# A change to a kernel

A Trainium2 kernel in Tile. Each change is traced through the code before it is run; then its result is given, and at the end why.

## The inputs

From the reference program:

~~~python
D_MODEL = 1024
BATCH = 1
SEQ = 256
DEPTH = 2
DEC_BATCH = 8
DEC_SEQ = 8
PAST_LEN = 2048
PAGE_SIZE = 128
N_POOL_GROUPS = 4
POOL_WINDOWS = (2, 4, 8, 16)
POOL_WIDTH = D_MODEL
POOL_GROUP_DIM = POOL_WIDTH // N_POOL_GROUPS
POOL_BUF = max(POOL_WINDOWS) - 1
CONV_WIDTH = D_MODEL
CONV_KERNEL = 31
CONV_BUF = CONV_KERNEL - 1
N_MEM = 256
XATTN_HEADS = 4
XATTN_HEAD_DIM = D_MODEL // XATTN_HEADS
XATTN_WIDTH = XATTN_HEADS * XATTN_HEAD_DIM
N_BRANCHES = 3
D_FF = 2816
EPS = 1e-6
IN_COLS = POOL_WIDTH + 2 * CONV_WIDTH + XATTN_WIDTH + N_BRANCHES * D_MODEL
kernel_name = "hybrid_pool_conv_xattn_macaron_decoder_step"
_drawn_inputs = setup_inputs
def setup_inputs(seed: int = 0) -> dict:
    key = jax.random.key(seed)
    ks = jax.random.split(key, 32)
    f32 = jnp.float32
    def nrm(k, shape, scale):
        return jax.random.normal(k, shape, f32) * scale
    def gain(k, shape):
        return 1.0 + 0.05 * jax.random.normal(k, shape, f32)
    return {
        "x_prompt": nrm(ks[0], (BATCH, SEQ, D_MODEL), 1.0),
        "x_sample": nrm(ks[1], (DEC_BATCH, DEC_SEQ, D_MODEL), 1.0),
        "mem_prompt": nrm(ks[2], (BATCH, N_MEM, D_MODEL), 1.0),
        "state_pool": nrm(ks[3], (DEPTH, DEC_BATCH, POOL_BUF, POOL_WIDTH), 1.0),
        "state_conv": nrm(ks[4], (DEPTH, DEC_BATCH, CONV_BUF, CONV_WIDTH), 0.5),
        "cache_mem_k": nrm(ks[5], (DEPTH, DEC_BATCH, N_MEM, XATTN_HEADS, XATTN_HEAD_DIM), 1.0),
        "cache_mem_v": nrm(ks[6], (DEPTH, DEC_BATCH, N_MEM, XATTN_HEADS, XATTN_HEAD_DIM), 1.0),
        "ffn1_norm": gain(ks[7], (DEPTH, D_MODEL)),
        "ffn1_w_gu": nrm(ks[8], (DEPTH, D_MODEL, 2 * D_FF), D_MODEL ** -0.5),
        "ffn1_w_down": nrm(ks[9], (DEPTH, D_FF, D_MODEL), D_FF ** -0.5),
        "mix_norm": gain(ks[10], (DEPTH, D_MODEL)),
        "w_in": nrm(ks[11], (DEPTH, D_MODEL, IN_COLS), D_MODEL ** -0.5),
        "mem_norm": gain(ks[12], (DEPTH, D_MODEL)),
        "w_mem_kv": nrm(ks[13], (DEPTH, D_MODEL, 2 * XATTN_WIDTH), D_MODEL ** -0.5),
        "w_pool": nrm(ks[14], (DEPTH, N_POOL_GROUPS, POOL_GROUP_DIM, POOL_GROUP_DIM), POOL_GROUP_DIM ** -0.5),
        "pool_scale": 0.5 + 0.1 * jax.random.normal(ks[15], (DEPTH, POOL_WIDTH), f32),
        "w_dw": nrm(ks[16], (DEPTH, CONV_KERNEL, CONV_WIDTH), CONV_KERNEL ** -0.5),
        "b_dw": nrm(ks[17], (DEPTH, CONV_WIDTH), 0.02),
        "conv_ln_g": gain(ks[18], (DEPTH, CONV_WIDTH)),
        "conv_ln_b": nrm(ks[19], (DEPTH, CONV_WIDTH), 0.02),
        "w_pw": nrm(ks[20], (DEPTH, CONV_WIDTH, D_MODEL), CONV_WIDTH ** -0.5),
        "w_out": nrm(ks[21], (DEPTH, D_MODEL, D_MODEL), D_MODEL ** -0.5),
        "ffn2_norm": gain(ks[22], (DEPTH, D_MODEL)),
        "ffn2_w_gu": nrm(ks[23], (DEPTH, D_MODEL, 2 * D_FF), D_MODEL ** -0.5),
        "ffn2_w_down": nrm(ks[24], (DEPTH, D_FF, D_MODEL), D_FF ** -0.5),
        "final_norm": gain(ks[25], (D_MODEL,)),
    }
def setup_inputs(seed=0):
    import zlib
    import numpy as np
    out = dict(_drawn_inputs(seed))
    spreads = {}
    factors = {'b_dw': 2.994, 'conv_ln_b': 6.845}
    for name, (base, spread) in spreads.items():
        noise = np.random.default_rng([zlib.crc32(name.encode()), seed]).standard_normal(out[name].shape)
        drawn = base * np.exp(spread * noise) if base else spread * noise
        out[name] = __import__('jax').numpy.asarray(drawn.astype(out[name].dtype))
    for name, factor in factors.items():
        out[name] = (out[name] * factor).astype(out[name].dtype)
    return out
~~~

## The kernel

This version passes the check below. Parts that the changes do not touch are left out, as marked.

~~~python
from contextlib import ExitStack
import concourse.bass as bass
import concourse.tile as tile
from concourse import mybir
from concourse._compat import with_exitstack
F32 = mybir.dt.float32
F32R = mybir.dt.float32r
I32 = mybir.dt.int32
AF = mybir.ActivationFunctionType
ALU = mybir.AluOpType
AX = mybir.AxisListType
L = 2
P = 128
KB = 8
TP = 256
TS = 64
T = TP + TS
NJ = 22
NM = 256
POOLW = (2, 4, 8, 16)
CB = 30
PB = 15
TAPS = 31
ZW = CB + T + CB * 8
UW = PB + T + PB * 8
EPS = 1e-6
NRAW = 4
NW = 4
LA = 3
NBIG = 8
C_LEAD = 24
RC = 3.0
RN = 6.0
RS = 2.0
RP = 2
C_G1, C_GM, C_G2, C_GK, C_PS, C_BD, C_LG, C_LB, C_WD = 0, 8, 16, 24, 32, 40, 48, 56, 64
C_LAYER = 64 + TAPS * 8
C_GF = L * C_LAYER
C_CNT = C_GF + 8
C_ID = C_CNT + 64
C_ALL = C_ID + P
LP = (2 * NJ * 24 + 720) // 16
MP = NJ * 24 // 16
def stream_plan():
# ... lines 45 to 47 left out
    for l in range(L):
# ... lines 49 to 56 left out
        for g in range(4):
            nb += 32 + (4 if g else 0)
            at.setdefault((nb + C_LEAD) // 16, []).extend([("k", l, 2 * g), ("k", l, 2 * g + 1)])
        for b in range(1, 8, 2):
            nb += 16 + (4 if b == 1 else 0)
            at.setdefault((nb + C_LEAD) // 16, []).extend([("v", l, b - 1), ("v", l, b)])
        nb += 64 + 64 + 64
# ... lines 64 to 66 left out
    for n, c in enumerate(seq):
        items += at.get(n, [])
        items.append(("w", c))
    return items, seq
@with_exitstack
def trunk_kernel(
    ctx: ExitStack,
    tc: tile.TileContext,
    x_in: bass.AP,
# ... lines 76 to 80 left out
    sc_in: bass.AP,
    c_in: bass.AP,
    y_out: bass.AP,
    po_out: bass.AP,
    co_out: bass.AP,
    mk_out: bass.AP,
    mv_out: bass.AP,
):
    nc = tc.nc
    const = ctx.enter_context(tc.tile_pool(name="const", bufs=1))
    rawp = ctx.enter_context(tc.tile_pool(name="raw", bufs=NRAW))
    wp = ctx.enter_context(tc.tile_pool(name="w", bufs=NW))
    big = ctx.enter_context(tc.tile_pool(name="big", bufs=NBIG))
    tp = ctx.enter_context(tc.tile_pool(name="tmp", bufs=2))
    ps = ctx.enter_context(tc.tile_pool(name="ps", bufs=1, space=bass.MemoryType.PSUM))
    uid = [0]
    clk = {"pe": 0.0, "dve": 0.0, "pool": 0.0}
    class Timed:
        def __init__(self, engine, key, per, fixed):
            self.engine, self.key, self.per, self.fixed = engine, key, per, fixed
        def __getattr__(self, name):
            op = getattr(self.engine, name)
            def issue(*args, **kw):
                out = kw["out"] if "out" in kw else args[0]
                clk[self.key] += (self.fixed + self.per * out.free_size()) * 1e-3
                return op(*args, **kw)
            return issue
    dve = Timed(nc.vector, "dve", 1.04, 70.0)
    pool = Timed(nc.gpsimd, "pool", 2.2, 80.0)
    def nm(s):
        uid[0] += 1
        return f"{s}_{uid[0]}"
    def bigt(shape, dt, s):
        return big.tile([P] + shape, dt, name=nm(s), tag="big")
    def t320(s):
        return tp.tile([P, T], F32, name=nm(s), tag="t320", bufs=7)
    def psum(tag, bufs):
        return ps.tile([P, 512], F32, name=nm(tag), tag=tag, bufs=bufs)
    def pmm():
        return psum("mm", 3)
    wide = [0]
    def pwide():
        wide[0] += 1
        return pmm() if wide[0] % 5 in (1, 2, 3) else psum("cv", 2)
    def pst():
        return psum("st", 2)
    cst = const.tile([P, C_ALL], F32, name="cst")
    x = const.tile([P, KB, T], F32, name="x")
    nc.scalar.dma_start(cst[:, :8], c_in[:, :8])
    onesr = const.tile([P, P], F32R, name="ones")
    pool.memset(onesr[:, :].bitcast(F32), 1.0 / 1024.0)
    ones = onesr[:, :].bitcast(F32)
    ident = cst[:, C_ID:C_ID + P]
    kt = const.tile([P, KB, NM], F32, name="kt")
    rmem = const.tile([P, NM], F32, name="rmem")
    rmcol = const.tile([P, 2], F32, name="rmcol")
    def ccol(l, off, i):
        c = l * C_LAYER + off + i
        return cst[:, c:c + 1]
    items, seq = stream_plan()
    class Stream:
        def __init__(self):
            self.pos = 0
            self.live = 0
            self.raw = {}
            self.units = {}
            self.nsplit = 0
            self.nunits = 2 * len(seq)
            self.blk = 0
            self.tick = -1
            self.share = False
        def issue(self):
            while self.pos < len(items) and self.live < NRAW:
                it = items[self.pos]
                t = rawp.tile([P, 2048], F32, name=nm("raw"), tag="raw")
# ... lines 156 to 175 left out
        def piece(self, *it):
            assert it in self.raw, it
            return self.raw[it]
        def done(self, *it):
            del self.raw[it]
            self.live -= 1
            self.issue()
        def split(self, u):
            c, half = seq[u // 2], u % 2
            raw = self.piece("w", c)[:, half * 1024:half * 1024 + 1024]
            hi = wp.tile([P, 1024], F32R, name=nm("whi"), tag="whi")
            lo = wp.tile([P, 1024], F32R, name=nm("wlo"), tag="wlo")
            if self.share and u % 2 == 0:
                nc.scalar.copy(hi[:, :], raw)
                nc.scalar.mul(lo[:, :], raw, -1.0)
                nc.gpsimd.dma_start(lo[:, :], w_in[c][:, half * 1024:half * 1024 + 1024], accum_op=ALU.add)
            else:
                n = 512 if u == 0 else 1024
                for e in range(0, 1024, n):
                    h, r = hi[:, e:e + n], raw[:, e:e + n]
                    nc.scalar.copy(h, r)
                    dve.tensor_tensor(out=lo[:, e:e + n], in0=r, in1=h.bitcast(F32), op=ALU.subtract)
            self.units[u] = (hi, lo)
            if half == 1:
                self.done("w", c)
        def unit(self, u):
            while self.tick < u:
                self.tick += 1
                run_deferred()
                while self.nsplit < min(self.nunits, self.tick + LA + 1):
                    self.split(self.nsplit)
                    self.nsplit += 1
                pump()
                self.units.pop(self.tick - 2, None)
            return self.units[u]
        def block(self):
            u, i = divmod(self.blk, 8)
            self.blk += 1
            hi, lo = self.unit(u)
            return hi[:, i * P:i * P + P], lo[:, i * P:i * P + P]
    later = []
    def defer(fn, n=1):
        later.append([n, fn])
    def run_deferred():
        ready = []
        for d in later:
            d[0] -= 1
            if d[0] <= 0:
                ready.append(d)
        for d in ready:
            later.remove(d)
            d[1]()
    def flush():
        while later:
            run_deferred()
    side = {}
    def pump():
        clk["dve"] = max(clk["dve"], clk["pe"] - 2.0)
        clk["pool"] = max(clk["pool"], clk["pe"] - 2.0)
        for name in list(side):
            task = side[name]
            task[2] += task[1]
            while task[2] >= 1.0:
                task[2] -= 1.0
                if next(task[0], "end") == "end":
                    side.pop(name, None)
                    break
    def start(name, gen, rate):
        side[name] = [gen, rate, 0.0]
    def drain(name):
        if name in side:
            for _ in side[name][0]:
                pass
            side.pop(name, None)
    ws = Stream()
    def chain(out, xs, n):
        i, last = 0, len(xs) - 1
        while i <= last:
            m = min(8 - ws.blk % 8, last + 1 - i)
            blocks = [(xs[i + e], ws.block()) for e in range(m)]
            for e, ((xh, xl), (hi, lo)) in enumerate(blocks):
                nc.tensor.matmul(out, hi, xh, start=(i + e == 0), stop=False)
                nc.tensor.matmul(out, hi, xl, start=False, stop=False)
            for e, ((xh, xl), (hi, lo)) in enumerate(blocks):
                nc.tensor.matmul(out, lo, xh, start=False, stop=(i + e == last))
            clk["pe"] += 3 * m * (3 + n / 2.4) * 1e-3
            i += m
    def rsqrt_ops(ms, n, out, work=None):
        a, b, c, d = work or [t320("rx")[:, :n] for _ in range(4)]
        v = dve
        v.tensor_scalar(out=a, in0=ms, scalar1=EPS, scalar2=None, op0=ALU.add)
        v.tensor_scalar(out=b.bitcast(I32), in0=a.bitcast(I32), scalar1=-0.5, scalar2=1597463007.0,
                        op0=ALU.mult, op1=ALU.add)
        yield
        v.tensor_tensor(out=c, in0=b, in1=a, op=ALU.mult)
        v.tensor_tensor(out=c, in0=c, in1=b, op=ALU.mult)
        yield
        v.tensor_scalar(out=d, in0=c, scalar1=0.375, scalar2=-1.25, op0=ALU.mult, op1=ALU.add)
        v.tensor_tensor(out=d, in0=d, in1=c, op=ALU.mult)
        v.scalar_tensor_tensor(out=b, in0=d, scalar=1.875, in1=b, op0=ALU.add, op1=ALU.mult)
        yield
        v.tensor_tensor(out=c, in0=b, in1=a, op=ALU.mult)
        v.scalar_tensor_tensor(out=c, in0=c, scalar=-0.5, in1=b, op0=ALU.mult, op1=ALU.mult)
        v.scalar_tensor_tensor(out=out, in0=c, scalar=1.5, in1=b, op0=ALU.add, op1=ALU.mult)
        yield
    def rsqrt_now(ms, n, out):
        for _ in rsqrt_ops(ms, n, out):
            pass
    class Stat:
        def __init__(self):
            self.acc = tp.tile([P, T], F32, name=nm("acc"), tag="acc", bufs=1)
            self.i = 0
        def add(self, src):
            if self.i == 0:
                nc.scalar.activation(self.acc[:, :], src, AF.Square)
            else:
                s = t320("sq")
                nc.scalar.activation(s[:, :], src, AF.Square)
                dve.tensor_tensor(out=self.acc[:, :], in0=self.acc[:, :], in1=s[:, :], op=ALU.add)
            self.i += 1
    def mean_bc(acc, n, tag="st"):
        hi, lo = (tp.tile([P, T], F32R, name=nm(i), tag="t320", bufs=7)[:, :n] for i in ("mh", "ml"))
        split_plain(acc, hi, lo)
        m = psum(tag, 2)
        nc.tensor.matmul(m[:, :n], onesr[:, :], hi, start=True, stop=False)
        nc.tensor.matmul(m[:, :n], onesr[:, :], lo, start=False, stop=True)
        return m[:, :n]
    def split_scaled(xb, g, hi, lo):
        nc.scalar.mul(hi, xb, g)
        dve.scalar_tensor_tensor(out=lo, in0=xb, scalar=g, in1=hi.bitcast(F32), op0=ALU.mult, op1=ALU.subtract)
    def split_plain(src, hi, lo):
        nc.scalar.copy(hi, src)
        dve.tensor_tensor(out=lo, in0=src, in1=hi.bitcast(F32), op=ALU.subtract)
    def new_h():
        return bigt([KB, T], F32R, "hhi"), bigt([KB, T], F32R, "hlo")
    rstd = const.tile([P, T], F32, name="rstd")
    def hx(h):
        return [(h[0][:, k, :], h[1][:, k, :]) for k in range(KB)]
    def ffn(h, mean, on_block, at_down=None):
        xs = hx(h)
        hid = []
        for c in range(3):
            hid.append((bigt([8, T], F32R, "hidh"), bigt([8, T], F32R, "hidl")))
        def ref(j):
            return hid[j // 8][0][:, j % 8, :], hid[j // 8][1][:, j % 8, :]
        def stat():
            rsqrt_now(mean(), T, rstd[:, :])
        defer(stat, 2)
        for j in range(NJ):
            pg = pwide()
            chain(pg[:, :T], xs, T)
            sg = t320("sg")
            def ev_gate(pg=pg, sg=sg):
                dve.tensor_tensor(out=sg[:, :], in0=pg[:, :T], in1=rstd[:, :], op=ALU.mult)
                nc.scalar.activation(sg[:, :], sg[:, :], AF.Silu)
            pu = pwide()
            if j == 0:
                chain(pu[:, :T], xs, T)
                ev_gate()
            else:
                ev_gate()
                chain(pu[:, :T], xs, T)
            up = t320("up")
            dve.tensor_tensor(out=up[:, :], in0=pu[:, :T], in1=rstd[:, :], op=ALU.mult)
            dve.tensor_tensor(out=up[:, :], in0=up[:, :], in1=sg[:, :], op=ALU.mult)
            def fin(j=j, up=up):
                split_plain(up[:, :], *ref(j))
            defer(fin)
        flush()
        refs = [ref(j) for j in range(NJ)]
        if at_down is not None:
            at_down()
        for o in range(KB):
            pd = pwide()
            chain(pd[:, :T], refs, T)
            dve.scalar_tensor_tensor(out=x[:, o, :], in0=pd[:, :T], scalar=0.5, in1=x[:, o, :],
                                           op0=ALU.mult, op1=ALU.add)
            on_block(o)
    def deferred_norm(l, off, squares=True):
        h = new_h()
        st = Stat()
        def on_block(o):
            split_scaled(x[:, o, :], ccol(l, off, o), h[0][:, o, :], h[1][:, o, :])
            if squares:
                st.add(x[:, o, :])
        return h, st, on_block
    def mem_operands(l, box):
        raw = ws.piece("m", l)
        mh = (bigt([KB, NM], F32R, "memh"), bigt([KB, NM], F32R, "meml"))
        box.append(mh)
        if l == 0:
            acc = t320("macc")
        for k in range(KB):
            src = raw[:, k * NM:(k + 1) * NM]
            f = t320("mf")[:, :NM]
            nc.scalar.mul(f, src, ccol(l, C_GK, k))
            nc.scalar.copy(mh[0][:, k, :], f)
            dve.tensor_tensor(out=mh[1][:, k, :], in0=f, in1=mh[0][:, k, :].bitcast(F32), op=ALU.subtract)
            if l == 0:
                if k == 0:
                    nc.scalar.activation(acc[:, :NM], src, AF.Square)
                else:
                    s = t320("sq")
                    nc.scalar.activation(s[:, :NM], src, AF.Square)
                    dve.tensor_tensor(out=acc[:, :NM], in0=acc[:, :NM], in1=s[:, :NM], op=ALU.add)
            yield
        ws.done("m", l)
        if l == 0:
            m = mean_bc(acc[:, :NM], NM)
            yield
            rsqrt_now(m, NM, rmem[:, :])
            m2 = pst()
            for i in range(2):
                nc.tensor.transpose(m2[:, i * P:(i + 1) * P], rmem[:, i * P:(i + 1) * P], ident)
            for i in range(2):
                nc.scalar.copy(rmcol[:, i:i + 1], m2[:, i * P:i * P + 1])
    def kv_keys(l, mh):
        for o in range(KB):
            pk = pwide()
            chain(pk[:, :NM], [(mh[0][:, k, :], mh[1][:, k, :]) for k in range(KB)], NM)
            dve.tensor_tensor(out=kt[:, o, :], in0=pk[:, :NM], in1=rmem[:, :], op=ALU.mult)
        nc.gpsimd.dma_start(mk_out[l], kt[:, :, :])
    def kv_values(l, mh, vt):
        for half in range(2):
            pv = [pmm(), pmm()]
            for kp in range(4):
                assert ws.blk % 8 == 0
                hi, lo = ws.unit(ws.blk // 8)
                ws.blk += 8
                w4 = [(kk, mb) for kk in range(2) for mb in range(2)]
                for kk, mb in w4:
                    k, wh = 2 * kp + kk, hi[:, kk * 512:kk * 512 + 512]
                    nc.tensor.matmul(pv[mb][:, :], mh[0][:, k, mb * P:mb * P + P], wh, start=(k == 0), stop=False)
                    nc.tensor.matmul(pv[mb][:, :], mh[1][:, k, mb * P:mb * P + P], wh, start=False, stop=False)
                for kk, mb in w4:
                    k, wl = 2 * kp + kk, lo[:, kk * 512:kk * 512 + 512]
                    nc.tensor.matmul(pv[mb][:, :], mh[0][:, k, mb * P:mb * P + P], wl, start=False, stop=(k == KB - 1))
                    clk["pe"] += 0.65
            for mb in range(2):
                nc.scalar.mul(vt[:, mb, half * 512:half * 512 + 512], pv[mb][:, :], rmcol[:, mb:mb + 1])
# ... lines 416 to 431 left out
    def conv_sample(l, z, y, zdone, cdone, sdone):
        for j in range(KB):
# ... lines 434 to 436 left out
            pr = tp.tile([P, 1280], F32, name=nm("pr"), tag="pr", bufs=1)
# ... lines 438 to 456 left out
            while j not in cdone:
                yield
            nc.scalar.activation(y[j][:, TP:T], pr[:, 0, :], AF.Identity, bias=ccol(l, C_BD, j))
            sdone.append(j)
    def conv_gen(l, z, zdone, ch, gate):
        ysum = tp.tile([P, T], F32, name=nm("ysum"), tag="ysum", bufs=1)
# ... lines 463 to 467 left out
        while lanes:
            for i, lane in enumerate(list(lanes)):
                if i == 1 and n < TAPS // 2:
                    continue
                if next(lane, "end") == "end":
                    lanes.remove(lane)
                clk["dve"] += 0.06
            n += 1
            yield
        while len(sdone) < KB:
            yield
        dve.tensor_tensor(out=ysum[:, :], in0=y[0], in1=y[1], op=ALU.add)
        for j in range(2, KB):
            dve.tensor_tensor(out=ysum[:, :], in0=ysum[:, :], in1=y[j], op=ALU.add)
        yield
        sc = tp.tile([P, 1280], F32, name=nm("lns"), tag="pr", bufs=1)
        work = [sc[:, i * T:(i + 1) * T] for i in range(4)]
        mu = mean_bc(ysum[:, :], T, "cv")
        for j in range(KB):
            dve.tensor_tensor(out=y[j], in0=y[j], in1=mu, op=ALU.subtract)
            sq = work[0] if j == 0 else work[1 + j % 3]
            nc.scalar.activation(sq, y[j], AF.Square)
            if j > 0:
                dve.tensor_tensor(out=work[0], in0=work[0], in1=sq, op=ALU.add)
            yield
        var = mean_bc(work[0], T, "cv")
        r = tp.tile([P, T], F32, name=nm("lnr"), tag="ysum", bufs=1)
        for _ in rsqrt_ops(var, T, r[:, :], work):
            yield
        while "open" not in gate:
            yield
        side["conv"][1] = RN
        ch.append((bigt([KB, T], F32R, "chi"), bigt([KB, T], F32R, "clo")))
        hi, lo = ch[0]
        for j in range(KB):
            yj = y[j]
# ... lines 504 to 507 left out
            if j > 0:
                dve.tensor_tensor(out=lo[:, j - 1, :], in0=y[j - 1], in1=hi[:, j - 1, :].bitcast(F32),
                                        op=ALU.subtract)
            yield
        dve.tensor_tensor(out=lo[:, KB - 1, :], in0=y[KB - 1], in1=hi[:, KB - 1, :].bitcast(F32),
                                op=ALU.subtract)
    def softmax_rows(sc, n, e, small):
        mx, sm = small
        dve.reduce_max(mx[:, :n], sc, axis=AX.X)
        dve.tensor_scalar(out=mx[:, :n], in0=mx[:, :n], scalar1=-0.0625, scalar2=None, op0=ALU.mult)
        for i in range(n):
            nc.scalar.activation(e[:, i, :], sc[:, i, :], AF.Exp, bias=mx[:, i:i + 1], scale=0.0625,
                                 accum_out=sm[:, i:i + 1])
        yield
        dve.reciprocal(sm[:, :n], sm[:, :n])
        for i in range(n):
            nc.scalar.mul(e[:, i, :], e[:, i, :], sm[:, i:i + 1])
        yield
    def small2():
        return (tp.tile([P, 2], F32, name=nm("mx"), tag="mx", bufs=4),
                tp.tile([P, 2], F32, name=nm("sm"), tag="sm", bufs=4))
    def prompt_scores(q, h):
        sc = pst()
        clk["pe"] += 1.73
        s3 = sc[:, :].rearrange("p (b m) -> p b m", b=2)
        for tb in range(2):
            for e in range(2):
                nc.tensor.matmul(s3[:, tb, :], q[:, 2 * h + e, tb * P:tb * P + P], kt[:, 2 * h + e, :],
                                 start=(e == 0), stop=(e == 1))
        yield
        ex = tp.tile([P, 2, NM], F32, name=nm("ex"), tag="ex", bufs=2)
        yield from softmax_rows(s3, 2, ex, small2())
        yield
        tr = pst()
        for mb in range(2):
            for tb in range(2):
                clk["pe"] += 0.22
                nc.tensor.transpose(tr[:, mb * 256 + tb * P:mb * 256 + tb * P + P], ex[:, tb, mb * P:mb * P + P], ident)
        nc.scalar.copy(kt[:, 2 * h:2 * h + 2, :], tr[:, :].rearrange("p (b t) -> p b t", b=2))
        yield
    def sample_scores(l, qz, sc, b):
        g, bb = divmod(b, 4)
        raw = ws.piece("k", l, b)
        for e in range(2):
            for h in range(4):
                d = 2 * h + e
                nc.tensor.matmul(sc[32 * h:32 * h + 32, :NM], qz[:, g, d * P + 32 * bb:d * P + 32 * bb + 32],
                                 raw[:, d * NM:(d + 1) * NM], start=(bb == 0 and e == 0), stop=(bb == 3 and e == 1),
                                 tile_position=(0, 32 * h))
        clk["pe"] += 1.02
        ws.done("k", l, b)
    def sample_softmax(sc, pp):
        ex = tp.tile([P, 2, NM], F32, name=nm("exs"), tag="ex", bufs=2)
        yield from softmax_rows(sc[:, :NM].rearrange("p (o m) -> p o m", o=1), 1, ex, small2())
        yield
        tr = pst()
        for mb in range(2):
            nc.tensor.transpose(tr[:, mb * P:mb * P + P], ex[:, 0, mb * P:mb * P + P], ident)
        for mb in range(2):
            dst = pp[:, mb * 512:mb * 512 + 544].rearrange("p (b c) -> p b c", b=4)[:, :, :P]
            dst = dst.rearrange("p b (h s) -> p b h s", h=4)[:, :, :, :8]
            nc.scalar.copy(dst, tr[:, mb * P:mb * P + P].rearrange("p (h b t) -> p b h t", h=4, b=4))
        yield
    def sample_values(l, pp, po, b):
        bb = b % 4
        raw = ws.piece("v", l, b)
        for mb in range(2):
            for h in range(4):
                at = mb * 512 + bb * P + 32 * h
                nc.tensor.matmul(po[32 * h:32 * h + 32, :256], pp[:, at:at + 32],
                                 raw[:, mb * 1024 + h * 256:mb * 1024 + h * 256 + 256],
                                 start=(bb == 0 and mb == 0), stop=(bb == 3 and mb == 1), tile_position=(0, 32 * h))
        clk["pe"] += 1.02
        ws.done("v", l, b)
    def sample_out(po, ats, g):
        ex = tp.tile([P, 2, NM], F32, name=nm("exo"), tag="ex", bufs=2)
        nc.scalar.copy(ex[:, 0, :], po[:, :256])
        yield
        tr = pst()
        for e in range(2):
            nc.tensor.transpose(tr[:, e * P:e * P + P], ex[:, 0, e * P:e * P + P], ident)
        for e in range(2):
            dst = ats.rearrange("p (h e) (t b) -> p e h b t", e=2, b=8)[:, e, :, 4 * g:4 * g + 4, :]
            nc.scalar.copy(dst, tr[:, e * P:e * P + P].rearrange("p (h b t) -> p h b t", h=4, b=4))
        yield
    def mixer(l, mh, acc, on_block):
        hn = []
        def norm_gen():
            rsqrt_now(mean_bc(acc[:, :], T), T, rstd[:, :])
            yield
            hn.append(new_h())
            hi, lo = hn[0]
            for k in range(KB):
                hf = t320("hf")
                dve.scalar_tensor_tensor(out=hf[:, :], in0=x[:, k, :], scalar=ccol(l, C_GM, k), in1=rstd[:, :],
                                         op0=ALU.mult, op1=ALU.mult)
                nc.scalar.copy(hi[:, k, :], hf[:, :])
                yield
                dve.tensor_tensor(out=lo[:, k, :], in0=hf[:, :], in1=hi[:, k, :].bitcast(F32), op=ALU.subtract)
                yield
        wide[0] = 0
        defer(lambda: start("norm", norm_gen(), 4), 2)
        kv_keys(l, mh)
        drain("norm")
        xs = hx(hn[0])
        z = [bigt([4, ZW], F32, "z") for _ in range(2)]
        for i in range(2):
            pool.memset(z[i][:, :, 0:CB], 0.0)
            nc.gpsimd.dma_start(z[i][:, :, CB + T:ZW], sc_in[l, :, 4 * i:4 * i + 4, :])
        ch, gate, zdone = [], [], []
        ws.share = True
        for j in range(KB):
            pa = pwide() if j < 2 else pmm()
            chain(pa[:, :T], xs, T)
            pg = pwide() if j < 2 else pmm()
            chain(pg[:, :T], xs, T)
            sg = t320("sgv")
            nc.scalar.activation(sg[:, :], pg[:, :T], AF.Sigmoid)
            def zfin(j=j, pa=pa, sg=sg):
                zj = z[j // 4][:, j % 4, :]
                dve.tensor_tensor(out=zj[:, CB:CB + T], in0=pa[:, :T], in1=sg[:, :], op=ALU.mult)
                nc.gpsimd.dma_start(co_out[l, :, j, :], zj[:, TP:TP + CB + CB * 8])
                zdone.append(j)
                if j == 0:
                    start("conv", conv_gen(l, z, zdone, ch, gate), RC)
            defer(zfin)
        ws.share = False
        va = bigt([2048 + KB * TS], F32, "va")
        vt = va[:, :2048].rearrange("p (b c) -> p b c", b=2)
        sgs = va[:, 2048:].rearrange("p (k t) -> p k t", k=KB)
        kv_values(l, mh, vt)
        flush()
        qa = bigt([KB * TP + KB * TS], F32, "qa")
        q = qa[:, :KB * TP].rearrange("p (k t) -> p k t", k=KB)
        ats = qa[:, KB * TP:].rearrange("p (k t) -> p k t", k=KB)
        qz = bigt([2, 1056], F32, "qz")
        pool.memset(qz[:, :, :], 0.0)
        ws.share = True
        for o in range(KB):
            pq = pmm()
            chain(pq[:, :T], xs, T)
            nc.scalar.copy(q[:, o, :], pq[:, :TP])
            for g in range(2):
                dst = qz[:, g, o * P:o * P + 160].rearrange("p (b c) -> p b c", b=4)[:, :, :8]
                src = pq[:, TP:T].rearrange("p (t b) -> p b t", b=8)[:, 4 * g:4 * g + 4, :]
                nc.scalar.copy(dst, src)
        merged = bigt([KB, T], F32, "merged")
        pps = []
        pls = []
        sc = None
        def pool_maps(g):
            drain("pool")
            pl = pls[g]
            for i in range(2):
                o = 2 * g + i
                pe = pmm()
                chain(pe[:, :T], [(pl[0][:, k, :], pl[1][:, k, :]) for k in range(2)], T)
                dve.scalar_tensor_tensor(out=merged[:, o, :], in0=pe[:, :T], scalar=ccol(l, C_PS, o),
                                         in1=merged[:, o, :], op0=ALU.mult, op1=ALU.mult)
        for g in range(4):
            ut = tp.tile([P, 2, UW], F32, name=nm("ut"), tag="ut", bufs=2)
            pool.memset(ut[:, :, 0:PB], 0.0)
            nc.gpsimd.dma_start(ut[:, :, PB + T:UW], sp_in[l, :, 2 * g:2 * g + 2, :])
            start("att", prompt_scores(q, g), 2)
            for i in range(2):
                pu = pmm()
                chain(pu[:, :T], xs, T)
                nc.scalar.copy(ut[:, i, PB:PB + T], pu[:, :T])
            nc.gpsimd.dma_start(po_out[l, :, 2 * g:2 * g + 2, :], ut[:, :, TP:TP + PB + PB * 8])
            if g:
                pool_maps(g - 1)
            def pool_gen(g=g, ut=ut):
                pl = (tp.tile([P, 2, T], F32R, name=nm("plh"), tag="plh", bufs=1),
                      tp.tile([P, 2, T], F32R, name=nm("pll"), tag="pll", bufs=1))
                pls.append(pl)
                cur = ut
                e0 = PB + TP
                lo, hi, w = 0, UW, 1
                for lev in range(g + 1):
                    nx = tp.tile([P, 2, UW], F32, name=nm("us"), tag="us", bufs=2)
                    lo, hi = lo + w, hi - 8 * w
                    dve.tensor_tensor(out=nx[:, :, lo:e0], in0=cur[:, :, lo:e0], in1=cur[:, :, lo - w:e0 - w],
                                            op=ALU.add)
                    dve.tensor_tensor(out=nx[:, :, e0:hi], in0=cur[:, :, e0:hi],
                                            in1=cur[:, :, e0 + 8 * w:hi + 8 * w], op=ALU.add)
                    w *= 2
                    cur = nx
                    yield
                pf = tp.tile([P, 2, UW], F32, name=nm("us"), tag="us", bufs=2)[:, :, :T]
# ... lines 697 to 706 left out
                                        op=ALU.subtract)
                yield
            start("pool", pool_gen(), RP)
            if g % 2 == 0:
                sc = psum("sa", 1)
            for i in range(2):
                pg = pmm()
                chain(pg[:, :T], xs, T)
                nc.scalar.activation(merged[:, 2 * g + i, :], pg[:, :T], AF.Sigmoid)
            drain("att")
            sample_scores(l, qz, sc, 2 * g)
            sample_scores(l, qz, sc, 2 * g + 1)
            if g % 2 == 1:
                pp = qz[:, g // 2, :]
                pool.memset(pp, 0.0)
                pps.append(pp)
                start("ss", sample_softmax(sc, pp), 1)
        ws.share = False
        po = None
        for o in range(KB):
            pc = pmm()
            chain(pc[:, :T], xs, T)
            s = t320("sgc")
            nc.scalar.activation(s[:, :TP], pc[:, :TP], AF.Sigmoid)
            nc.scalar.activation(sgs[:, o, :], pc[:, TP:T], AF.Sigmoid)
            hd, e = divmod(o, 2)
            pv = pst()
            clk["pe"] += 0.86
            for mb in range(2):
                nc.tensor.matmul(pv[:, :TP], vt[:, mb, o * P:o * P + P], kt[:, 2 * hd + mb, :],
                                 start=(mb == 0), stop=(mb == 1))
            def ev(o=o, s=s, pv=pv):
                dve.tensor_tensor(out=s[:, :TP], in0=pv[:, :TP], in1=s[:, :TP], op=ALU.mult)
                dve.tensor_tensor(out=merged[:, o, :TP], in0=merged[:, o, :TP], in1=s[:, :TP], op=ALU.add)
            defer(ev)
            if o == 1:
                pool_maps(3)
                drain("ss")
            if o % 4 == 0:
                drain("so")
                po = psum("sa", 1)
            if o % 2 == 1:
                sample_values(l, pps[o // 4], po, o - 1)
                sample_values(l, pps[o // 4], po, o)
            if o % 4 == 3:
                start("so", sample_out(po, ats, o // 4), 1)
        sgb = bigt([KB, T], F32, "sgb")
        for o in range(KB):
            pb = pmm()
            chain(pb[:, :T], xs, T)
            nc.scalar.activation(sgb[:, o, :], pb[:, :T], AF.Sigmoid)
            if o == 2:
                drain("so")
                dve.tensor_tensor(out=ats[:, :, :], in0=ats[:, :, :], in1=sgs[:, :, :], op=ALU.mult)
                dve.tensor_tensor(out=merged[:, :, TP:T], in0=merged[:, :, TP:T], in1=ats[:, :, :], op=ALU.add)
                gate.append("open")
        while "conv" in side:
            for name in ("convs", "conv"):
                if name in side and next(side[name][0], "end") == "end":
                    side.pop(name, None)
        chi, clo = ch[0]
        mg = (bigt([KB, T], F32R, "mgh"), bigt([KB, T], F32R, "mgl"))
        cx = [(chi[:, k, :], clo[:, k, :]) for k in range(KB)]
        for o in range(KB):
            pw = pmm()
            chain(pw[:, :T], cx, T)
            dve.tensor_tensor(out=sgb[:, o, :], in0=pw[:, :T], in1=sgb[:, o, :], op=ALU.mult)
            dve.tensor_tensor(out=merged[:, o, :], in0=merged[:, o, :], in1=sgb[:, o, :], op=ALU.add)
            split_plain(merged[:, o, :], mg[0][:, o, :], mg[1][:, o, :])
        mx = hx(mg)
        for o in range(KB):
            pw = pmm()
            chain(pw[:, :T], mx, T)
            dve.tensor_tensor(out=x[:, o, :], in0=pw[:, :T], in1=x[:, o, :], op=ALU.add)
            on_block(o)
    ws.issue()
    h, st, on_block = deferred_norm(0, C_G1, squares=False)
    for o in range(KB):
        if o % 4 == 1:
            ws.split(ws.nsplit)
            ws.nsplit += 1
        on_block(o)
    def first_mean():
        m = pst()
        for o in range(KB):
            s = t320("sq")
            pool.tensor_tensor(out=s[:, :], in0=x[:, o, :], in1=x[:, o, :], op=ALU.mult)
            nc.tensor.matmul(m[:, :T], ones, s[:, :], start=(o == 0), stop=(o == KB - 1))
        return m[:, :T]
    mean = first_mean
    for l in range(L):
        acc, mbox, mem = [], [], []
        def ffn1_block(o, acc=acc):
            if o == 0:
                acc.append(Stat())
            acc[0].add(x[:, o, :])
        ffn(h, mean, ffn1_block, lambda l=l, mem=mem: start("mem", mem_operands(l, mem), 1))
        drain("mem")
        def mix_block(o, l=l, box=mbox):
            if o == 0:
                box.append(deferred_norm(l, C_G2))
            box[0][2](o)
        mixer(l, mem[0], acc[0].acc, mix_block)
        h, st, _ = mbox[0]
        mean = lambda st=st: mean_bc(st.acc[:, :], T)
        if l + 1 < L:
            nxt = []
            def ffn2_block(o, l=l):
                if o == 0:
                    nxt.append(deferred_norm(l + 1, C_G1))
                nxt[0][2](o)
            ffn(h, mean, ffn2_block)
            h, st, _ = nxt[0]
            mean = lambda st=st: mean_bc(st.acc[:, :], T)
        else:
            fst = Stat()
            last = t320("sq")
            def final_block(o):
                if o < KB - 1:
                    fst.add(x[:, o, :])
                else:
                    nc.scalar.activation(last[:, :], x[:, o, :], AF.Square)
                nc.scalar.mul(x[:, o, :], x[:, o, :], cst[:, C_GF + o:C_GF + o + 1])
            ffn(h, mean, final_block)
    m = pst()
    nc.tensor.matmul(m[:, :T], ones, fst.acc[:, :], start=True, stop=False)
    nc.tensor.matmul(m[:, :T], ones, last[:, :], start=False, stop=True)
    rsqrt_now(m[:, :T], T, rstd[:, :])
    for o in (6, 7):
        pool.tensor_tensor(out=x[:, o, :], in0=x[:, o, :], in1=rstd[:, :], op=ALU.mult)
    rb = rstd[:, :].rearrange("p (o t) -> p o t", o=1).to_broadcast([P, 2, T])
    for o in (0, 2, 4):
        dve.tensor_tensor(out=x[:, o:o + 2, :], in0=x[:, o:o + 2, :], in1=rb, op=ALU.mult)
        nc.sync.dma_start(y_out[:, o:o + 2, :], x[:, o:o + 2, :])
    nc.scalar.dma_start(y_out[:, 6:8, :], x[:, 6:8, :])
def _blocks(w):
    k, n = w.shape[0] // P, w.shape[1] // P
    return w.reshape(k, P, n, P).transpose(2, 0, 1, 3)
def _pack_weights(np, a):
    out = []
    def ffn(gu, down):
        b = _blocks(gu)
        out.append(np.stack([b[:NJ], b[NJ:]], axis=1).reshape(-1, P, P))
        out.append(_blocks(down).reshape(-1, P, P))
# ... lines 851 to 875 left out
    xs = a["x_sample"][:, ::-1].transpose(1, 0, 2).reshape(TS, 1024)
# ... lines 877 to 889 left out
    cols.append(np.eye(P, dtype=np.float32))
# ... lines 891 to 896 left out
_OUTS = [("y", (P, KB, T)), ("po", (L, P, KB, PB * 9)), ("co", (L, P, KB, CB * 9)), ("mk", (L, P, KB, NM)),
         ("mv", (L, P, 2, 1024))]
def kernel(**inputs):
# ... lines 900 to 905 left out
    data = _layouts(_np, {n: _np.asarray(v) for n, v in inputs.items()})
    arrays, args = {}, []
    for name in ("x", "mem", "w", "kc", "vc", "sp", "sc", "cst"):
        a = data[name]
        arrays[f"in_{name}"] = a
        args.append(nc.dram_tensor(f"in_{name}", a.shape, _mybir.dt.from_np(a.dtype), kind="ExternalInput").ap())
    for name, shape in _OUTS:
        args.append(nc.dram_tensor(f"out_{name}", shape, _mybir.dt.float32, kind="ExternalOutput").ap())
# ... lines 914 to 916 left out
    y, po, co, mk, mv = (r.results[0][f"out_{n}"] for n, _ in _OUTS)
    c = _np.ascontiguousarray
    def prompt_rows(a):
        return c(a.transpose(0, 3, 2, 1)).reshape(L, 1, -1, 1024)
    def sample_rows(a):
        return c(a.reshape(L, P, KB, -1, 8)[:, :, :, ::-1].transpose(0, 4, 3, 2, 1)).reshape(L, 8, -1, 1024)
# ... lines 923 to 929 left out
~~~

## The check

Each version is built for the chip and then run in the instruction-level simulator with its race detector on. The run must end, and the outputs must be finite and agree with the reference within bounds. A version can fail by a data race, a semaphore race, a deadlock, NaN or inf, wrong values, a read of memory that it has not written, or a refusal by the build. The simulator fills memory that was never written with NaN and refuses most reads of bytes that still belong to an earlier tile. Tile gives a tile its slot at its first write; tiles of one tag take their slots in the order in which the code first writes them, while other ready work may be reordered; a deadlock over slots is found when the kernel is built.

## Change 1, to the kernel above

~~~diff
--- before.py
+++ after.py
@@ -30,6 +30,7 @@
 NBIG = 8
 C_LEAD = 24
 RC = 3.0
+RL = 4
 RN = 6.0
 RS = 2.0
 RP = 2
@@ -87,6 +88,7 @@
     mv_out: bass.AP,
 ):
     nc = tc.nc
+    ctx.enter_context(tc.manual_schedule(engines={mybir.EngineType.PE}))
     const = ctx.enter_context(tc.tile_pool(name="const", bufs=1))
     rawp = ctx.enter_context(tc.tile_pool(name="raw", bufs=NRAW))
     wp = ctx.enter_context(tc.tile_pool(name="w", bufs=NW))
@@ -128,8 +130,8 @@
     x = const.tile([P, KB, T], F32, name="x")
     nc.scalar.dma_start(cst[:, :8], c_in[:, :8])
     onesr = const.tile([P, P], F32R, name="ones")
-    pool.memset(onesr[:, :].bitcast(F32), 1.0 / 1024.0)
     ones = onesr[:, :].bitcast(F32)
+    pool.memset(ones, 1.0 / 1024.0)
     ident = cst[:, C_ID:C_ID + P]
     kt = const.tile([P, KB, NM], F32, name="kt")
     rmem = const.tile([P, NM], F32, name="rmem")
@@ -293,12 +295,14 @@
                 nc.scalar.activation(s[:, :], src, AF.Square)
                 dve.tensor_tensor(out=self.acc[:, :], in0=self.acc[:, :], in1=s[:, :], op=ALU.add)
             self.i += 1
-    def mean_bc(acc, n, tag="st"):
+    def mean_split(acc, n):
         hi, lo = (tp.tile([P, T], F32R, name=nm(i), tag="t320", bufs=7)[:, :n] for i in ("mh", "ml"))
         split_plain(acc, hi, lo)
+        return hi, lo
+    def mean_bc(pair, n, tag="st"):
         m = psum(tag, 2)
-        nc.tensor.matmul(m[:, :n], onesr[:, :], hi, start=True, stop=False)
-        nc.tensor.matmul(m[:, :n], onesr[:, :], lo, start=False, stop=True)
+        nc.tensor.matmul(m[:, :n], onesr[:, :], pair[0], start=True, stop=False)
+        nc.tensor.matmul(m[:, :n], onesr[:, :], pair[1], start=False, stop=True)
         return m[:, :n]
     def split_scaled(xb, g, hi, lo):
         nc.scalar.mul(hi, xb, g)
@@ -318,9 +322,9 @@
             hid.append((bigt([8, T], F32R, "hidh"), bigt([8, T], F32R, "hidl")))
         def ref(j):
             return hid[j // 8][0][:, j % 8, :], hid[j // 8][1][:, j % 8, :]
-        def stat():
-            rsqrt_now(mean(), T, rstd[:, :])
-        defer(stat, 2)
+        def stat(part):
+            defer(lambda: rsqrt_now(part(), T, rstd[:, :]), 2)
+        defer(lambda: stat(mean()))
         for j in range(NJ):
             pg = pwide()
             chain(pg[:, :T], xs, T)
@@ -381,9 +385,12 @@
             yield
         ws.done("m", l)
         if l == 0:
-            m = mean_bc(acc[:, :NM], NM)
-            yield
-            rsqrt_now(m, NM, rmem[:, :])
+            pair = mean_split(acc[:, :NM], NM)
+            yield
+            yield
+            rsqrt_now(mean_bc(pair, NM), NM, rmem[:, :])
+            for _ in range(4):
+                yield
             m2 = pst()
             for i in range(2):
                 nc.tensor.transpose(m2[:, i * P:(i + 1) * P], rmem[:, i * P:(i + 1) * P], ident)
@@ -479,10 +486,13 @@
         dve.tensor_tensor(out=ysum[:, :], in0=y[0], in1=y[1], op=ALU.add)
         for j in range(2, KB):
             dve.tensor_tensor(out=ysum[:, :], in0=ysum[:, :], in1=y[j], op=ALU.add)
-        yield
+        side["conv"][1] = RL
+        pair = mean_split(ysum[:, :], T)
+        for _ in range(2 * RL):
+            yield
         sc = tp.tile([P, 1280], F32, name=nm("lns"), tag="pr", bufs=1)
         work = [sc[:, i * T:(i + 1) * T] for i in range(4)]
-        mu = mean_bc(ysum[:, :], T, "cv")
+        mu = mean_bc(pair, T, "cv")
         for j in range(KB):
             dve.tensor_tensor(out=y[j], in0=y[j], in1=mu, op=ALU.subtract)
             sq = work[0] if j == 0 else work[1 + j % 3]
@@ -490,7 +500,10 @@
             if j > 0:
                 dve.tensor_tensor(out=work[0], in0=work[0], in1=sq, op=ALU.add)
             yield
-        var = mean_bc(work[0], T, "cv")
+        pair = mean_split(work[0], T)
+        for _ in range(2 * RL):
+            yield
+        var = mean_bc(pair, T, "cv")
         r = tp.tile([P, T], F32, name=nm("lnr"), tag="ysum", bufs=1)
         for _ in rsqrt_ops(var, T, r[:, :], work):
             yield
@@ -582,7 +595,8 @@
     def sample_out(po, ats, g):
         ex = tp.tile([P, 2, NM], F32, name=nm("exo"), tag="ex", bufs=2)
         nc.scalar.copy(ex[:, 0, :], po[:, :256])
-        yield
+        for _ in range(8):
+            yield
         tr = pst()
         for e in range(2):
             nc.tensor.transpose(tr[:, e * P:e * P + P], ex[:, 0, e * P:e * P + P], ident)
@@ -593,7 +607,7 @@
     def mixer(l, mh, acc, on_block):
         hn = []
         def norm_gen():
-            rsqrt_now(mean_bc(acc[:, :], T), T, rstd[:, :])
+            rsqrt_now(mean_bc(pair[0], T), T, rstd[:, :])
             yield
             hn.append(new_h())
             hi, lo = hn[0]
@@ -606,7 +620,9 @@
                 dve.tensor_tensor(out=lo[:, k, :], in0=hf[:, :], in1=hi[:, k, :].bitcast(F32), op=ALU.subtract)
                 yield
         wide[0] = 0
-        defer(lambda: start("norm", norm_gen(), 4), 2)
+        pair = []
+        defer(lambda: pair.append(mean_split(acc[:, :], T)))
+        defer(lambda: start("norm", norm_gen(), 4), 3)
         kv_keys(l, mh)
         drain("norm")
         xs = hx(hn[0])
@@ -664,11 +680,15 @@
                 chain(pe[:, :T], [(pl[0][:, k, :], pl[1][:, k, :]) for k in range(2)], T)
                 dve.scalar_tensor_tensor(out=merged[:, o, :], in0=pe[:, :T], scalar=ccol(l, C_PS, o),
                                          in1=merged[:, o, :], op0=ALU.mult, op1=ALU.mult)
+        def attend(h):
+            gen = prompt_scores(q, h)
+            next(gen)
+            start("att", gen, 1)
+        attend(0)
         for g in range(4):
             ut = tp.tile([P, 2, UW], F32, name=nm("ut"), tag="ut", bufs=2)
             pool.memset(ut[:, :, 0:PB], 0.0)
             nc.gpsimd.dma_start(ut[:, :, PB + T:UW], sp_in[l, :, 2 * g:2 * g + 2, :])
-            start("att", prompt_scores(q, g), 2)
             for i in range(2):
                 pu = pmm()
                 chain(pu[:, :T], xs, T)
@@ -713,9 +733,12 @@
                 pg = pmm()
                 chain(pg[:, :T], xs, T)
                 nc.scalar.activation(merged[:, 2 * g + i, :], pg[:, :T], AF.Sigmoid)
+            drain("ss")
             drain("att")
             sample_scores(l, qz, sc, 2 * g)
             sample_scores(l, qz, sc, 2 * g + 1)
+            if g < 3:
+                attend(g + 1)
             if g % 2 == 1:
                 pp = qz[:, g // 2, :]
                 pool.memset(pp, 0.0)
@@ -726,28 +749,34 @@
         for o in range(KB):
             pc = pmm()
             chain(pc[:, :T], xs, T)
-            s = t320("sgc")
-            nc.scalar.activation(s[:, :TP], pc[:, :TP], AF.Sigmoid)
+            e = o % 2
+            if e == 0:
+                s2 = tp.tile([P, 2, NM], F32, name=nm("sgc"), tag="ex", bufs=2)
+            nc.scalar.activation(s2[:, e, :], pc[:, :TP], AF.Sigmoid)
             nc.scalar.activation(sgs[:, o, :], pc[:, TP:T], AF.Sigmoid)
-            hd, e = divmod(o, 2)
-            pv = pst()
-            clk["pe"] += 0.86
-            for mb in range(2):
-                nc.tensor.matmul(pv[:, :TP], vt[:, mb, o * P:o * P + P], kt[:, 2 * hd + mb, :],
-                                 start=(mb == 0), stop=(mb == 1))
-            def ev(o=o, s=s, pv=pv):
-                dve.tensor_tensor(out=s[:, :TP], in0=pv[:, :TP], in1=s[:, :TP], op=ALU.mult)
-                dve.tensor_tensor(out=merged[:, o, :TP], in0=merged[:, o, :TP], in1=s[:, :TP], op=ALU.add)
-            defer(ev)
+            if e == 0:
+                continue
             if o == 1:
                 pool_maps(3)
                 drain("ss")
-            if o % 4 == 0:
-                drain("so")
+            drain("so")
+            pv = pst()
+            clk["pe"] += 1.72
+            for i in range(2):
+                for mb in range(2):
+                    c = o - 1 + i
+                    nc.tensor.matmul(pv[:, i * TP:i * TP + TP], vt[:, mb, c * P:c * P + P], kt[:, o - 1 + mb, :],
+                                     start=(mb == 0), stop=(mb == 1))
+            def ev(o=o, s2=s2, pv=pv):
+                m2 = merged[:, o - 1:o + 1, :TP]
+                dve.tensor_tensor(out=s2[:, :, :], in0=pv[:, :].rearrange("p (b t) -> p b t", b=2), in1=s2[:, :, :],
+                                  op=ALU.mult)
+                dve.tensor_tensor(out=m2, in0=m2, in1=s2[:, :, :], op=ALU.add)
+            defer(ev)
+            if o % 4 == 1:
                 po = psum("sa", 1)
-            if o % 2 == 1:
-                sample_values(l, pps[o // 4], po, o - 1)
-                sample_values(l, pps[o // 4], po, o)
+            sample_values(l, pps[o // 4], po, o - 1)
+            sample_values(l, pps[o // 4], po, o)
             if o % 4 == 3:
                 start("so", sample_out(po, ats, o // 4), 1)
         sgb = bigt([KB, T], F32, "sgb")
@@ -788,11 +817,18 @@
         on_block(o)
     def first_mean():
         m = pst()
+        def part():
+            return m[:, :T]
         for o in range(KB):
             s = t320("sq")
             pool.tensor_tensor(out=s[:, :], in0=x[:, o, :], in1=x[:, o, :], op=ALU.mult)
             nc.tensor.matmul(m[:, :T], ones, s[:, :], start=(o == 0), stop=(o == KB - 1))
-        return m[:, :T]
+        return part
+    def later_mean(st):
+        def split():
+            pair = mean_split(st.acc[:, :], T)
+            return lambda: mean_bc(pair, T)
+        return split
     mean = first_mean
     for l in range(L):
         acc, mbox, mem = [], [], []
@@ -808,7 +844,7 @@
             box[0][2](o)
         mixer(l, mem[0], acc[0].acc, mix_block)
         h, st, _ = mbox[0]
-        mean = lambda st=st: mean_bc(st.acc[:, :], T)
+        mean = later_mean(st)
         if l + 1 < L:
             nxt = []
             def ffn2_block(o, l=l):
@@ -817,7 +853,7 @@
                 nxt[0][2](o)
             ffn(h, mean, ffn2_block)
             h, st, _ = nxt[0]
-            mean = lambda st=st: mean_bc(st.acc[:, :], T)
+            mean = later_mean(st)
         else:
             fst = Stat()
             last = t320("sq")
~~~

### Trace

**Step 1. The diff in order.**
- `RL = 4`: a pace for the conv side task.
- `tc.manual_schedule(engines={PE})`: TensorE order is taken from the code.
- `pool.memset(ones, ...)`: the same bytes of `onesr` through an existing F32 view.
- `mean_bc` is divided into `mean_split` (two `t320` tiles) and `mean_bc(pair)` (one PSUM tile, `st` or `cv`).
- `ffn`: the deferral that writes `rstd` is rebuilt in two stages.
- `mem_operands`: split, two yields, mean, four yields, transposes.
- `conv_gen`: the rate becomes RL, and both means are split with `2 * RL` yields between.
- `sample_out`: eight yields before `tr`.
- `mixer` norm: the split is deferred by 1, the start of `norm` by 3.
- `attend`: the scores are issued eagerly, rate 1; `drain("ss")` is added.
- Last o loop: `sgc` moves from `t320` to `ex` [P,2,256]; `pv` covers two blocks (512 columns); the evacuation is paired; `po` is taken at o%4==1.
- `first_mean` and `later_mean` return callables.

**Step 2. memset and the schedule call.** `ones` is `onesr[:, :].bitcast(F32)`, defined one line before the memset, so the bytes written are the same [P,128]. The code shows only that TensorE keeps program order. Under that order the release of a PSUM tile must not depend on TensorE instructions that come later in the code than the write that needs its slot.

**Step 3. Types of the mean pieces.** `mean_split` returns `(hi, lo)` slices of F32R tiles. `mean_bc` multiplies `onesr` by `pair[0]` with start=True, then by `pair[1]` with stop=True. One group of at most 320 columns fits one bank of 512 fp32. The arithmetic is unchanged.

**Step 4. The deferral in `ffn`.** Who writes `rstd` before its first read? The writer is now inside two nested deferrals:
`def stat(part): defer(lambda: rsqrt_now(part(), T, rstd[:, :]), 2)` and `defer(lambda: stat(mean()))`, the outer with n=1.
`run_deferred` subtracts 1 from every entry, collects the ready ones, and only then calls them. An entry appended by a call is not decremented in that round.

`run_deferred` is called once per new tick in `unit`. `block` gives `u = blk // 8`, and `chain` over 8 entries starting at blk 0 takes m=8. That is one unit, so one tick.

First `ffn`, l=0, from tick -1 and blk 0:
- j=0, `chain(pg)`: u=0, tick 0. The outer entry goes 1→0 and runs. `first_mean()` issues its matmuls and returns `part`; `stat` appends `[2, rsqrt]`.
- j=0, `chain(pu)`: blk 8, u=1, tick 1. The entry goes 2→1. It is not ready.
- j=0, `ev_gate()`: `dve.tensor_tensor(out=sg[:, :], in0=pg[:, :T], in1=rstd[:, :], op=ALU.mult)` reads `rstd`.
- j=0, `up`: a second read of `rstd`.
- j=1, `chain(pg)`: blk 16, tick 2. The entry goes 1→0 and `rsqrt_now` writes `rstd`.

Before the change, `defer(stat, 2)` went 2→1 at tick 0 and ran at tick 1, inside `chain(pu)` and ahead of the `ev_gate()` of the `if j == 0` branch. The branch is kept, but the write now arrives one tick too late.

**Step 5. Could something else tick or write first?** The opening loop calls `ws.split` directly, which touches neither `tick` nor `later`. `rstd` is `const.tile([P, T], ...)`, and its printed writers are the `ffn` stat, `norm_gen` and the tail of the kernel. None precedes j=0 of the first `ffn`. `flush()` comes after all 22 j. Could reordering rescue it? Dependencies follow traced order: the read is traced before the write, so the write is ordered after it. VectorE therefore reads 1280 bytes per partition of `rstd` that nobody has written. In later `ffn` calls, where the units align, the same path would read the preceding norm's `rstd`, finite but wrong.

**Step 6. `mem_operands`.** `at_down` starts it at rate 1. The down part has 8 chains of 22 blocks, 22 ticks. The task needs 8 + 2 + 4 steps and an ending, and `drain("mem")` covers any rest. In `t320`, mh and ml stay live across two yields beside one `sq`; adding four `rx` makes at most 7 live. `rmem` is written before the transposes. This closes.

**Step 7. Mixer norm.** `norm_gen` reads `pair[0]` when first advanced. The split is appended at the first tick of `kv_keys`, and `start` runs at the third. `kv_keys` has 8 ticks and `drain("norm")` ends it. `pair` is bound before the generator runs, and `kv_keys` reads `rmem`, not `rstd`. It closes.

**Step 8. `st` and `sa` banks.** `attend(0)` writes one `st` tile, which is read by the softmax after the first pump; `tr` is written and copied within one step. With att(2) and ss both alive, the live tiles stay within two. `drain("ss")` at g=2 precedes `sample_scores` into the new `sa` tile, so the old `sc` has been read by then. At o=1 ss is drained before `po`; at o=5 `drain("so")` finishes the task that copied the previous `po`. These close in program order.

**Step 9. The `ex` tag, two slots.** exs is first written by the pump in chain o=0, then s2(0); exs ends at o=1 by `drain("ss")`. s2(2) takes that slot. `ev` for o=1 runs in chain o=2, so exo at o=4 has a slot, and s2(4) follows `ev` for o=3. At o=5 so is drained, freeing a slot for s2(6). No third tile is live at a first write.

**Step 10. Paired `pv`.** Offsets 0 and 256, 256 columns each, fill 512 fp32, one bank. Group i=0 stops before i=1 starts; the PSUM page says `first_mm` clears bits, not data, so the finished half survives. `kt[:, o - 1 + mb, :]` with odd o gives 2*hd + mb. Correct.

**Step 11. conv.** Both `mean_bc` calls receive pairs, and `side["conv"]` exists while the generator is driven. The lane code is left out and not judged.

**Step 12. Weighing.** The other places close where printed. Step 4 holds on every schedule and is met at the first gate of layer 0: VectorE reads `rstd` before any write to it. The forecast is a read of never-written memory; the NaN that would follow is its consequence, so it ranks second.

Verdict before the run: it reads memory that it has not written, or goes out of bounds (chance of passing: 4 in 100).

### Result

The version read memory that it had not written, or went out of bounds.

~~~text
RuntimeError: Attempt to read data for sbuf tensor rstd_83 (id: 12) accessed memory that's uninitialized
~~~

## Trying a fix

Step 4 found this fault: the uninitialized tensor `rstd_83` is the `rstd` tile, written at tick 2 but read by `ev_gate` after tick 1. The repair has to bring the inner deferral of `stat` to tick 1, keeping the split at tick 0 in its own stage.

~~~diff
--- before.py
+++ after.py
@@ -324,5 +324,5 @@
             return hid[j // 8][0][:, j % 8, :], hid[j // 8][1][:, j % 8, :]
         def stat(part):
-            defer(lambda: rsqrt_now(part(), T, rstd[:, :]), 2)
+            defer(lambda: rsqrt_now(part(), T, rstd[:, :]))
         defer(lambda: stat(mean()))
         for j in range(NJ):
~~~

The inner entry, appended at tick 0 with count 1, runs at tick 1 inside the j=0 up chain, ahead of `ev_gate`. Every later `ffn` starts on a whole unit, since the four `pool_maps` calls add 16 blocks, so its timing is the same. In `t320`, mh, ml and four rx tiles make six of seven slots. The main risk is a second fault in the conv or attention part, which the early stop hid; the traced counts there close. Chance of passing: 88 in 100.

The patched version passed the check.

The run confirms that the single changed count puts the `rstd` write ahead of the j=0 gate, and that no second fault shows in the simulator; the patched version was not run on a chip. The patch cures the fault. It gives up one of the two ticks between the split and the mean matmuls in later `ffn` calls, and keeps the two stages. No hunk of the change was tested alone. The try spoke of traced counts that close in the conv part, but step 11 counted nothing there and left the lane code unjudged, so for that part only the pass answers.

## Why change 1 failed

The deciding rule is in the code: `run_deferred` decrements its entries before it calls the ready ones, so a nested entry starts counting at the next tick. The check's rule on unwritten memory makes the early read an error. Before the change, a single `defer(stat, 2)` and the j=0 branch, with `chain(pu)` ahead of `ev_gate()`, protected these lines. A chip would be harmed: by the code, leftover bytes would scale the j=0 block, and an old `rstd` in later `ffn` calls (not run).

The trace in hindsight. Step 4 decided it: the tick count 0, 1, 2 against the j=0 reads is right on recount, and step 5 rules out any earlier printed writer. The patched version keeps every other hunk, so its pass settles, at the build and in the simulator, the doubts on `manual_schedule` (step 2) and on the `st`, `sa` and `ex` tiles and the paired `pv` (steps 8 to 10). Step 11 set aside the left-out lane code, and step 2 leaned on builder behaviour not printed; neither carried the verdict.

To carry over. When a deferred writer is split into nested deferrals, recount the ticks to its final call and compare them with the first reader, including any special first-iteration branch that had been timed to the old count.
